# A change to a kernel

A Trainium2 kernel in Tile. Each change is traced through the code before it is run; then its result is given, and at the end why.

## The inputs

From the reference program:

~~~python
D_MODEL = 1024
BATCH = 1
SEQ = 512
DEPTH = 1
EPS = 1e-6
A_HEAD_DIM = 64
A_HEADS_PER_GROUP = 4
A_GROUPS = ((128, 1), (512, 4), (2048, 16))
A_HEADS = A_HEADS_PER_GROUP * len(A_GROUPS)
A_WIDTH = A_HEADS * A_HEAD_DIM
A_OUT = A_HEADS_PER_GROUP * A_HEAD_DIM
A_ROT_DIM = A_HEAD_DIM // 4
A_ROPE_THETA = 500000.0
B_HEADS = 8
B_NOPE = 64
B_ROPE = 32
B_QK = B_NOPE + B_ROPE
B_V = 64
B_Q_RANK = 512
B_KV_RANK = 256
B_ROPE_THETA = 10000.0
B_BLOCK = 128
B_OUT = B_HEADS * B_V
D_FF = 4 * D_MODEL
IN_A = 3 * A_WIDTH
IN_B = B_Q_RANK + B_KV_RANK + B_ROPE
IN_G = 2 * D_MODEL
IN_TOTAL = IN_A + IN_B + IN_G
CHUNK = 64
Q_BLOCK = 128
NEG_BIG = -1e30
EXP_CLIP = 60.0
D_MIX = D_MODEL
N_MIXERS = 4
GROUP_W = D_MIX // N_MIXERS
S5_CH = 16
S5_GROUPS = GROUP_W // S5_CH
S5_STATE = 64
S5_DT_MIN = 1e-3
S5_DT_MAX = 1e-1
HG_HEADS = 4
HG_DH = GROUP_W // HG_HEADS
FOX_HEADS = 4
FOX_DH = GROUP_W // FOX_HEADS
ML_HEADS = 4
ML_DH = GROUP_W // ML_HEADS
ML_CONV = 4
F32 = jnp.float32
def setup_inputs(seed=0):
    out = dict(first_inputs(seed))
    for name, value in second_inputs(seed + 1).items():
        if name != "x":
            out[name + "_2"] = value
    return out
def setup_inputs(seed=0):
    import zlib
    import numpy as np
    out = dict(_drawn_inputs(seed))
    spreads = {}
    factors = {'b_gate': 7.981,
     's5_lambda_re_2': 64.0,
     's5_c_re_2': 2.726,
     'mix_gain_2': 5.301,
     'ln_mix_pre_2': 3.481,
     'ln_mix_post_2': 4.694,
     'ln_ffn_pre_2': 4.369,
     'ln_ffn_post_2': 22.994,
     's5_b_re_2': 2.791,
     's5_b_im_2': 2.947,
     's5_c_im_2': 5.696}
    for name, (base, spread) in spreads.items():
        noise = np.random.default_rng([zlib.crc32(name.encode()), seed]).standard_normal(out[name].shape)
        drawn = base * np.exp(spread * noise) if base else spread * noise
        out[name] = jnp.asarray(drawn.astype(out[name].dtype))
    for name, factor in factors.items():
        out[name] = (out[name] * factor).astype(out[name].dtype)
    return out
~~~

## The kernel

This version passes the check below. Parts that the changes do not touch are left out, as marked.

~~~python
import math
from contextlib import ExitStack, contextmanager
import numpy as np
import concourse.bass as bass
import concourse.tile as tile
from concourse import mybir
from concourse._compat import with_exitstack
F32 = mybir.dt.float32
F32R = mybir.dt.float32r
BF16 = mybir.dt.bfloat16
U32 = mybir.dt.uint32
I32 = mybir.dt.int32
AF = mybir.ActivationFunctionType
OP = mybir.AluOpType
AX = mybir.AxisListType
D = 1024
T = 512
KD = D // 128
EPS = 1e-6
NEG = -1e30
# ... lines 21 to 24 left out
def _units():
# ... lines 26 to 29 left out
    for g in range(3):
        for nm in ("q", "k", "v"):
# ... lines 32 to 34 left out
            for h, (k0, n) in enumerate(TMK[len(c)]):
                u[f"A{nm}{g}", h] = ("w_in", rows(k0, n), c)
# ... lines 37 to 54 left out
    for m in range(8):
        for g, n in enumerate(FF1):
            u["ff2", m, g] = ("w_ff2", rows(sum(FF1[:g]), n), list(range(128 * m, 128 * m + 128)))
    for nm, c0 in (("s5u", 0), ("hq", 256), ("hf", 512), ("fq", 1280), ("fk", 1536), ("mq", 2052), ("mk", 2308)):
        for m in range(2):
            u[nm, m] = ("w_in_2", rows(0, 8), list(range(c0 + 128 * m, c0 + 128 * m + 128)))
    for nm, c0 in (("hi", 768), ("hg", 1024), ("fv", 1792), ("mv", 2564), ("mo", 2820)):
# ... lines 62 to 64 left out
        for h, (k0, n) in enumerate(TMK[len(c)]):
# ... lines 66 to 71 left out
    for m in range(8):
        for g, n in enumerate(FF2):
# ... lines 74 to 91 left out
def _perm(g):
    n = np.arange(T)
# ... lines 94 to 96 left out
def _rope(tok, theta, rot):
    half = rot // 2
    f = np.float32
    inv = f(theta) ** (-(np.arange(half, dtype=f) * f(2.0) / f(rot)))
# ... lines 101 to 103 left out
def _consts():
# ... lines 105 to 117 left out
    ms = [np.where(o, 0.0, NEG) for o in ok]
    c["mask"] = np.concatenate(ms, 1).astype(np.float32)
# ... lines 120 to 135 left out
def _hmasks():
# ... lines 137 to 139 left out
    for L in (1, 2, 4, 8, 16, 32):
        m.append((s // (2 * L) == t // (2 * L)) & ((s // L) % 2 == 0) & ((t // L) % 2 == 1))
    return np.concatenate(m, 1).astype(np.uint32)
def pack(inp):
# ... lines 144 to 155 left out
    for k, (o, n) in PV.items():
        pv[:, o:o + n] = inp[k].reshape(n, 128).T
    xT = np.ascontiguousarray(inp["x"].reshape(T, KD, 128).transpose(2, 1, 0))
# ... lines 159 to 173 left out
    put("d", np.ascontiguousarray(inp["s5_d_2"].reshape(8, 32).T))
    put("gb", np.broadcast_to(inp["gate_bias_2"][None, :], (128, 12)))
    put("conv", inp["mlstm_conv_w_2"].reshape(4, 4, 128).transpose(2, 1, 0))
    put("wglu", inp["s5_w_glu_2"].reshape(2, 128, 256).transpose(1, 0, 2))
    return {"xT": xT, "wp": wp, "pv": pv, "cst": np.ascontiguousarray(cst), "p2": p2, "hm": _hmasks()}
@with_exitstack
def program(ctx: ExitStack, tc: tile.TileContext, A, out):
    nc = tc.nc
# ... lines 182 to 188 stand in the diff
    psum = ctx.enter_context(tc.tile_pool(name="ps", bufs=1, space=bass.MemoryType.PSUM))
    dram = ctx.enter_context(tc.tile_pool(name="scr", bufs=1, space=bass.MemoryType.DRAM))
    class CTX:
        pass
    @contextmanager
    def phase(name, **bufs):
# ... lines 195 to 199 left out
    def u(nm="u", dt=F32, tag="u"):
        if tag in GLOBAL:
            return gpool.tile([128, 512], dt, name=nm, tag=tag, bufs=GLOBAL[tag])
        return CTX.up.tile([128, 512], dt, name=nm, tag=tag, bufs=CTX.bufs[tag])
    def acc():
        return psum.tile([128, 512], F32, name="acc", tag="acc", bufs=4)
    def mps():
        return psum.tile([128, 512], F32, name="mps", tag="mps", bufs=2)
    def ops():
        return psum.tile([128, 512], F32, name="ops", tag="ops", bufs=2)
    def small(n, nm="s", bufs=8, p=128):
        return CTX.sp.tile([p, n], F32, name=nm, tag=f"s{nm}", bufs=bufs)
    pv = cp.tile([128, NPV], F32, name="pv")
    nc.scalar.dma_start(out=pv, in_=A["pv"])
# ... lines 214 to 223 left out
    def wload(keys, pieces=1, between=None, eng=DVE):
        tiles = []
        for key in keys:
            _, r, c = UNITS[key]
            n = len(r) * len(c)
            new = lambda nm, dt, bufs: wpool.tile([128, 1024], dt, name=nm, tag=nm, bufs=bufs)[:, 0:n]
            tiles.append((new("wraw", F32, WB[0]), new("whi", F32R, WB[1]), new("wlo", F32R, WB[1]),
                          UOFF[key], n, len(r)))
        for p in range(pieces):
            cut = lambda n: slice(p * n // pieces, (p + 1) * n // pieces)
            for raw, hi, lo, o, n, nk in tiles:
                nc.sync.dma_start(out=raw[:, cut(n)],
                                  in_=A["wp"][o:o + 128 * n].rearrange("(p n) -> p n", p=128)[:, cut(n)])
# ... lines 237 to 244 left out
    def wunit(*key):
        return wload([key[0] if len(key) == 1 else key])[0]
    def ktiles(units, col=0, n=128):
        return [(hi[:, k, col:col + n], lo[:, k, col:col + n]) for hi, lo in units for k in range(hi.shape[1])]
    def wtile(keys, eng=DVE):
        return ktiles([wload([key], eng=eng)[0] for key in keys])
    def wrows(nm, n, eng=DVE):
        return ktiles([wload([(nm, h)], eng=eng)[0] for h in range(len(TMK[n]))], 0, n)
    def mm3(ps, w, x, first, last):
        PE.matmul(ps, lhsT=w[0], rhs=x[0], start=first, stop=False)
        PE.matmul(ps, lhsT=w[0], rhs=x[1], start=False, stop=False)
        PE.matmul(ps, lhsT=w[1], rhs=x[0], start=False, stop=last)
# ... lines 257 to 265 left out
    def last_pe():
        return next(i for i in reversed(nc.cur_bb.bb.instructions) if i.engine == mybir.EngineType.PE)
    ALL = slice(0, T)
    HALF = (slice(0, 256), slice(256, 512))
    def lin(ps, w, xs, ts=ALL, ks=None):
        n = len(xs)
        for k in ks or range(n):
            mm3(ps, w[k], (xs[k][0][:, ts], xs[k][1][:, ts]), k == 0, k == n - 1)
    def lin_fm(xs, keys, eng=DVE):
        ps = acc()
        lin(ps, wtile(keys, eng), xs)
        return ps
    @contextmanager
    def in_order(engine):
        ins = nc.cur_bb.bb.instructions
        mark = ins[-1]
        yield
        start = next(k for k in reversed(range(len(ins))) if ins[k] is mark) + 1
        prev = None
        for i in [i for i in ins[start:] if i.engine == engine]:
            if prev is not None:
                tc.add_manual_dep(i, prev.name, mybir.DependencyInfo(
                    mybir.DependencyClass.NoSync, mybir.DependencyReason.DATA), reason="in order")
            prev = i
    def woven(steps, hooks):
        with in_order(mybir.EngineType.PE):
            for i, st in enumerate(steps):
                st()
                if i + 1 in hooks:
                    hooks[i + 1]()
            for i in sorted(hooks):
                if i > len(steps):
                    hooks[i]()
    def layer(ms, keys, xs, sink, first=0, carry=None, last=0, post=None, nxt=None, ahead=(), late=None):
        n = len(xs)
        head, body, tail = ms[:first], ms[first:len(ms) - last], ms[len(ms) - last:]
# ... lines 302 to 327 stand in the diff
            if i < len(ahead):
# ... lines 329 to 335 stand in the diff
            pss = {m: acc() for m in tail}
            for m in tail:
                lin(pss[m][:, HALF[0]], ws[m], xs, HALF[0])
                sink(m, pss[m][:, HALF[0]], HALF[0])
            woven([mm(pss[m][:, HALF[1]], ws[m], k, HALF[1]) for m in tail for k in range(n)],
                  {3: lambda: post.sums(HALF[0]), 13: lambda: post.spread(HALF[0])})
            for m in tail:
                sink(m, pss[m][:, HALF[1]], HALF[1])
            post.apply(HALF[0], nxt)
    class Fill:
        def __init__(self, lag=1):
            self.plan, self.later = [], [None] * lag
        def __call__(self, n=1):
            for _ in range(n):
                f = None
                while self.plan:
                    f = next(self.plan[0], 0)
# ... lines 353 to 355 left out
                    self.plan.pop(0)
# ... lines 357 to 360 left out
    def lin_tm(ps, xs, pick, w, c0, n):
        K = len(xs)
        for k in range(K):
            wh, wl = w[k]
            xh, xl = pick(xs[k][0]), pick(xs[k][1])
            mm3(ps, (xh, xl), (wh[:, c0:c0 + n], wl[:, c0:c0 + n]), k == 0, k == K - 1)
    class SumSq:
        def __init__(self):
            self.t, self.seen, self.extra = None, set(), {}
        def add(self, src, ts=ALL, eng=None, keep=False):
# ... lines 371 to 373 left out
            if n == (0, T):
                if not self.seen:
                    self.seen = {(h.start, h.stop) for h in HALF}
                    ACT.activation(self.t, src, AF.Square)
                else:
                    for h in HALF:
# ... lines 380 to 390 left out
        def sums(self, picks=None, ts=ALL):
            ps = mps()
            if picks is None:
                parts = []
                for h in HALF:
                    if ts.start <= h.start < ts.stop:
                        for t in (0, 128):
                            parts.append([self.t[:, h.start + t:h.start + t + 128]] +
                                         [e[:, t:t + 128] for e in self.extra.get(h.start, ())])
            else:
                parts = [[p(self.t)] for p in picks]
            for i, p in enumerate(parts):
                for n, a in enumerate(p):
                    PE.matmul(ps[0:a.shape[1], i:i + 1], lhsT=a, rhs=ones[:, 0:1], start=(n == 0),
                              stop=(n == len(p) - 1))
            return ps[:, 0:len(parts)]
# ... lines 407 to 411 left out
        DVE.tensor_scalar(t.bitcast(I32), xh.bitcast(I32), 1, None, op0=OP.logical_shift_right)
# ... lines 413 to 418 left out
    def spread(r, n=4):
        ps = mps()
        for i in range(n):
            PE.matmul(ps[:, 128 * i:128 * i + 128], lhsT=r[:, i:i + 1].to_broadcast([128, 128]), rhs=ident,
                      start=True, stop=True)
        return ps
    class Post:
        def __init__(self, gk, old, new, pre=None):
            self.gk, self.old, self.new, self.pre, self.ss = gk, old, new, pre, SumSq()
            self.ys = [u("y", tag="h") for _ in range(8)]
        def sink(self, m, ps, ts, part=None):
            y = self.ys[m][:, ts]
            if part is None:
                ACT.copy(y, ps)
            else:
                DVE.tensor_tensor(y, ps, part, op=OP.add)
            self.ss.add(ps if part is None else y, ts, POOL, keep=(m == 7))
        def sums(self, ts):
            j0, n = ts.start // 128, (ts.stop - ts.start) // 128
            self.r = r = cp.tile([128, 4], F32, name="rpost", tag="rpost", bufs=4)[:, 0:n]
            sums = self.ss.sums(ts=ts)
            if self.pre is None:
                rsq(r, sums, D)
            else:
                p = self.pre[:, j0:j0 + n]
                q = cp.tile([128, 4], F32, name="rpost2", tag="rpost2", bufs=2)[:, 0:n]
                DVE.tensor_tensor(q, p, p, op=OP.mult)
                DVE.tensor_tensor(q, q, sums, op=OP.mult)
                rsq(r, q, D)
                DVE.tensor_tensor(r, r, p, op=OP.mult)
        def spread(self, ts):
            self.R = spread(self.r, 2)[:, 0:256]
        def apply(self, ts, nxt):
            ys = [y[:, ts] for y in self.ys]
            hs = []
            for m in (0, 4):
                h = gpool.tile([128, 4, 256], F32, name="hr", tag="hr", bufs=2)
                nc.sync.dma_start(out=h, in_=self.old[:, m:m + 4, ts])
                hs += [h[:, i] for i in range(4)]
            with in_order(mybir.EngineType.DVE):
                for m in range(10):
                    if m < 8:
                        DVE.tensor_tensor(ys[m], ys[m], self.R, op=OP.mult)
                    if 1 <= m < 9:
                        DVE.scalar_tensor_tensor(ys[m - 1], ys[m - 1], pvc(self.gk, m - 1), hs[m - 1],
                                                 op0=OP.mult, op1=OP.add)
                        if nxt is not None:
                            nxt.high(self.ys[m - 1], m - 1, ts)
                        else:
                            nc.sync.dma_start(out=self.new[:, m - 1, ts], in_=ys[m - 1])
                    if m >= 2 and nxt is not None:
                        nxt.low(self.ys[m - 2], m - 2, ts)
            if nxt is not None and ts.start:
                for m in range(8):
                    nc.sync.dma_start(out=self.new[:, m, :], in_=self.ys[m])
    class Pre:
        def __init__(self, gk):
            self.gk, self.ss = gk, SumSq()
            self.xs = [(u("xh", F32R, tag="xs"), u("xl", F32R, tag="xs")) for _ in range(KD)]
            self.r = cp.tile([128, 4], F32, name=f"r_{gk}")
            self.R = None
        def high(self, h, k, ts):
            ACT.activation(self.xs[k][0][:, ts], h[:, ts], AF.Copy, scale=pvc(self.gk, k))
            self.ss.add(h[:, ts], ts, POOL, keep=(k >= 6))
        def low(self, h, k, ts):
            hi, lo = self.xs[k]
            DVE.scalar_tensor_tensor(lo[:, ts], h[:, ts], pvc(self.gk, k), hi.bitcast(F32)[:, ts],
                                     op0=OP.mult, op1=OP.subtract)
        def rows(self):
            self.R = u("R")
        def sums(self, ts):
            rsq(self.r[:, ts.start // 128:ts.stop // 128], self.ss.sums(ts=ts), D)
        def spread(self, ts):
            ACT.copy(self.R[:, ts], spread(self.r[:, ts.start // 128:ts.stop // 128], 2)[:, 0:256])
    def rope(X, tab, rot, eng):
        m, h = X.shape[0:2]
        half = rot // 2
# ... lines 496 to 500 left out
        eng.tensor_tensor(t2[:, :, 0:half], X[:, :, half:rot], b(tab[:, rot:rot + half]), op=OP.mult)
        eng.tensor_tensor(t2[:, :, half:rot], X[:, :, 0:half], b(tab[:, rot + half:2 * rot]), op=OP.mult)
        eng.tensor_tensor(X, t1, t2, op=OP.add)
    def tokpick(g, j):
        if g == 0:
            return lambda a: a[:, 128 * j:128 * j + 128]
        return lambda a: a[:, j:T:4]
    def mix1(new):
# ... lines 509 to 514 left out
        xs = []
        ssx = SumSq()
        def inputs(p):
            for k in (2 * p, 2 * p + 1):
                nc.sync.dma_start(out=H[k], in_=A["xT"][:, k, :])
                xs.append(split(H[k], pvc("norm_mix_pre", k), tag="xs", nm="x"))
        NZ = 3
        ws = [ktiles([w]) for w in wload([("Bz", m) for m in range(NZ)], 4, inputs)]
        nc.sync.dma_start(out=cst, in_=A["cst"][:, 0:nr])
        nc.sync.dma_start(out=ropes, in_=A["cst"][:, nr:nm_])
        nc.gpsimd.dma_start(out=maskb, in_=A["cst"][:, nm_:nm_ + 768])
        POOL.tensor_copy(identb, ident)
        zp = [acc() for _ in range(NZ)]
        for k in range(KD):
            for m in range(NZ):
                mm3(zp[m], ws[m][k], xs[k], k == 0, k == KD - 1)
# ... lines 531 to 539 left out
        for m in range(NZ, 6):
            zsink(m, lin_fm(xs, [("Bz", m)]))
        def shpick(b):
            lo, hi = max(128 * b - 64, 0), min(128 * b + 64, T)
            return lambda a: a[:, lo:hi]
        picks = [tokpick(g, j) for g in range(2) for j in range(4)] + [shpick(b) for b in range(5)]
        rps = ssx.sums(picks)
# ... lines 547 to 550 left out
        RX = u("RX")
        ACT.copy(RX, spread(r_tm))
# ... lines 553 to 565 left out
        with in_order(mybir.EngineType.PE):
            gates, OA, OB = mixers1(xs, zs, r_tm, rho, RX, rp, maskb, shpick)
        mix = []
        for m in range(8):
# ... lines 570 to 573 left out
            pa, pb = acc(), acc()
# ... lines 575 to 579 left out
            POOL.tensor_tensor(ta, ta, tb, op=OP.add)
            mix.append(split(ta, 0.5, tag="g", nm="mx"))
        po = Post("norm_mix_post", A["xT"], new)
        pre = Pre("norm_mlp_pre")
        layer(list(range(8)), lambda m: [("out", m)], mix, po.sink, last=TAIL, post=po, nxt=pre)
        return po, pre
    def mixers1(xs, zs, r_tm, rho, RX, rp, maskb, shpick):
        fill = Fill(2)
        scr = dram.tile([3, T, 8], F32, name="scr")
        kpeT = u("kpeT")[0:32]
        QKV = {g: {} for g in range(3)}
        def proj_v(g):
# ... lines 592 to 594 left out
            for j in range(5 if g == 0 else 4):
                ps = acc()
                m = 64 if g == 0 and j in (0, 4) else 128
                lin_tm(ps[0:m, 0:n], xs, shpick(j) if g == 0 else tokpick(g, j), us, 0, n)
# ... lines 599 to 605 left out
                if g == 0:
                    kp = small(32, "kp", 3)
                    ACT.activation(kp[0:m], ps[0:m, 256:288], AF.Copy, scale=r_tm[0:m, rc:rc + 1])
                    rope(kp[0:m, None, :], rp("ropeS", j, 64)[0:m], 32, POOL)
# ... lines 610 to 614 left out
        def proj_qk(g, nm):
            us = wrows(f"A{nm}{g}", 256)
            res = QKV[g][nm] = [u(f"{nm}T", tag="g"), u(f"{nm}T", tag="g")]
            tps = {}
            for j in range(4):
                ps = acc()
                lin_tm(ps[:, 0:256], xs, tokpick(g, j), us, 0, 256)
# ... lines 622 to 625 left out
                rope(t.rearrange("p (h d) -> p h d", h=4)[:, :, 0:16], rp("ropeA", 4 * (g > 0) + j, 32), 16, POOL)
# ... lines 627 to 647 left out
        def rows_b():
            DVE.tensor_scalar(rq, rho[:, 0:4], sB, None, op0=OP.mult)
            ACT.copy(RK, spread(rho[:, 4:8]))
        def proj_qr():
            us = ktiles([wunit("uqr")], 0, 256)
            for j in range(4):
                ps = acc()
# ... lines 655 to 670 left out
        def proj_vb():
            us = ktiles([wunit("uv")], 0, 512)
            for j in range(4):
                ps = acc()
# ... lines 675 to 677 left out
        def proj_pair(p):
            w = wtile([("uq", p)])
            ps = acc()
# ... lines 681 to 687 left out
            w = wtile([("uk", p)])
            ps = acc()
# ... lines 690 to 698 left out
        class ItemA:
# ... lines 700 to 705 left out
            def blocks(self, j):
                if self.g:
                    return [(128 * j, 128, j)]
                lo, hi = max(128 * j - 64, 0), min(128 * j + 192, T)
# ... lines 710 to 713 left out
            def scores(self):
# ... lines 715 to 717 left out
                S, self.P = acc(), u("P")
                Sv, Pv = (self.view(x, 1)[:, :, :, 0, 0:W] for x in (S, self.P))
                for jj, j in enumerate(self.js):
# ... lines 721 to 729 left out
                for jj, j in enumerate(self.js):
# ... lines 731 to 737 left out
            def turn(self):
# ... lines 739 to 741 left out
                for jj, j in enumerate(self.js):
                    for a in range(2):
                        for b, (c0, w, _) in enumerate(self.blocks(j)):
# ... lines 745 to 749 left out
                else:
                    for b, (c0, w, _) in enumerate(self.blocks(self.j0)):
                        cpy(PTv[0:w, 0, :, b], tpv[0:w, 0, :, b])
            def out(self):
                g, jp, e = self.g, self.j0 // 2, self.e
                if (g, jp) not in pos:
                    pos[g, jp] = ops()
                po = pos[g, jp].rearrange("p (j h d) -> p j h d", j=2, h=4)
                PTv = self.view(self.PT, self.nb)
                for jj, j in enumerate(self.js):
                    for a in range(2):
                        h = 2 * a + e
                        for b, (c0, w, v) in enumerate(self.blocks(j)):
# ... lines 763 to 767 left out
        def weights_a():
# ... lines 769 to 771 left out
            for o, pat in enumerate(("(i p) e -> p i e", "(p i) e -> p i e")):
# ... lines 773 to 788 left out
            for (g, jp), o in OG.items():
                x = 4 * (g > 0) + 2 * jp
                ov = o.rearrange("p (j h d) -> p j h d", j=2, h=4)
                POOL.tensor_tensor(ov, ov, w[:, x:x + 2, g, :, None].to_broadcast([128, 2, 4, 64]), op=OP.mult)
        OA = []
        def combine_a():
            for a in range(2):
                ps = acc()
                for g in range(3):
                    for j in range(4):
                        dst = ps[:, 128 * j:128 * j + 128] if g == 0 else ps[:, j:T:4]
# ... lines 800 to 803 left out
        class ItemB:
            def __init__(self, p, i, e):
                self.p, self.i, self.e = p, i, e
            def scores(self):
# ... lines 808 to 810 left out
                S = acc()
# ... lines 812 to 824 left out
            def out(self):
                p, i, e = self.p, self.i, self.e
                if i == 0 and e == 0:
                    pos["b", p] = ops()
# ... lines 829 to 847 left out
        def gate(m, tag):
            w, ps = wtile([("G", m)]), acc()
            lin(ps, w, xs, ks=range(0, 4))
            yield
            lin(ps, w, xs, ks=range(4, 8))
            gt = gates[m] = u("gt", tag=tag)
            DVE.tensor_tensor(gt, ps, RX, op=OP.mult)
# ... lines 855 to 862 left out
        for g in range(3):
            fill.plan.extend([proj_v(g), proj_qk(g, "q"), proj_qk(g, "k")])
        fill.plan.extend([mixed([proj_qr(), proj_vb()], (0, 0, 1, 0, 1, 0, 1, 1)), proj_pair(0)] + [gate(m, "g") for m in order[0:2]])
# ... lines 866 to 875 left out
        for n in range(len(items) + 4):
            if n < len(items):
                if n >= 16 and (n - 16) % 8 == 0:
                    p = (n - 16) // 8
                    if p < 3:
                        fill.plan.append(proj_pair(p + 1))
                    else:
                        fill.plan.extend(gate(m, "z") for m in order[2:14])
# ... lines 884 to 902 left out
        fill.plan.extend(gate(m, "g") for m in order[14:16])
        while fill.plan:
            fill()
        return gates, OA, OB
    def groups(sizes, tiles, xs, sink, carry, down, hid, post, nxt, between=()):
# ... lines 908 to 910 left out
        for g, n in enumerate(sizes):
            ms = list(range(n0, n0 + n))
            todo = [x for m in ms[lead:] for x in tiles(m)]
            layer(todo, lambda key: [key], xs, sink, first=0 if g else HEAD, carry=carry)
            lead = 1 if g + 1 < len(sizes) else 0
            layer([x for m in range(n0 + n, n0 + n + lead) for x in tiles(m)], lambda key: [key], xs, sink)
# ... lines 917 to 919 left out
            layer(list(range(8)), lambda m: [down(m, g)], [hid[m] for m in ms],
                  lambda m, ps, ts: part(g, last, m, ps, ts), last=TAIL if last else 0, post=post, nxt=nxt)
            n0 += n
    def add_part(po):
        def sink(g, last, m, ps, ts):
            y = po.ys[m][:, ts]
            if g == 0:
                ACT.copy(y, ps)
            elif not last:
                DVE.tensor_tensor(y, ps, y, op=OP.add)
            else:
                po.sink(m, ps, ts, part=y)
        return sink
    def ffn1(carry, old, new, between):
        r2 = cp.tile([128, 4], F32, name="r2f")
        pre = carry[1]
        hid = {}
        def sink(key, ps, ts):
            m = key[1]
            if m not in hid:
                hid[m] = u("hidh", F32R, tag="hid"), u("hidl", F32R, tag="hid")
            hi, lo = (t[:, ts] for t in hid[m])
            a = u("relu")[:, ts]
            ACT.activation(a, ps, AF.Relu)
            ACT.activation(hi, a, AF.Square)
            POOL.tensor_tensor(a, a, a, op=OP.mult)
            DVE.tensor_tensor(lo, a, hi.bitcast(F32), op=OP.subtract)
        def stats():
            DVE.tensor_scalar(r2, pre.ss.sums(), 1.0 / D, EPS, op0=OP.mult, op1=OP.add)
# ... lines 949 to 952 left out
        groups(FF1, lambda m: [("ff1", m)], pre.xs, sink, carry, lambda m, g: ("ff2", m, g), hid, po, nxt,
               [stats] + between[1:])
        return po, nxt
    def cmul(re, im, ar, ai, br, bi, t, eng=POOL):
# ... lines 957 to 962 left out
    class S5:
        def scalars(self):
            n5 = P2OFF["gb"][0]
            self.p2 = p2 = CTX.cp.tile([128, n5], F32, name="p2")
            nc.scalar.dma_start(out=p2, in_=A["p2"][:, 0:n5])
# ... lines 968 to 1032 left out
        def maps(self, hb):
# ... lines 1034 to 1038 left out
            for t in VP + CP + [C0]:
                POOL.memset(t, 0.0)
            def pad(dst, i, src, neg=False):
                d = dst.rearrange("p (b i e q) -> p b i e q", b=4, i=4, e=2)
                for e in range(2):
                    r = slice(64 * e, 64 * e + 64)
                    POOL.tensor_scalar(d[r, :, i, e, :], src[r], -1.0 if neg else 1.0, 0.0, op0=OP.mult, op1=OP.add)
# ... lines 1046 to 1088 left out
            POOL.memset(self.TM[hb], 0.0)
# ... lines 1090 to 1093 left out
        def tables(self):
            f = lambda t: t.rearrange("p (b c) -> p b c", b=4)
            cur = self.ph[1]
            for hb in range(2):
                self.RH[hb] = u("rh", tag="g")
                for c in range(2):
                    self.CT[c][hb] = u("ct", tag="g")
                    POOL.memset(f(self.CT[c][hb])[:, :, 0:1], 1.0 - c)
                DVE.tensor_copy(f(self.RH[hb]), self.rho4[:, 4 * hb:4 * hb + 4, None].to_broadcast([128, 4, 128]))
                POOL.memset(f(self.RH[hb])[:, :, 0:1], 0.0)
            other = (self.nx(), self.nx())
            ts = [u("s5u", tag="s5") for _ in range(2)]
# ... lines 1106 to 1115 left out
    def mix2(carry, old, new, s5):
        o2, ow = P2OFF["gb"][0], P2OFF["wglu"][0]
        p2, wglu = CTX.cp.tile([128, ow - o2], F32, name="p2b"), u("wglu")
        nc.gpsimd.dma_start(out=p2, in_=A["p2"][:, o2:ow])
        nc.gpsimd.dma_start(out=wglu, in_=A["p2"][:, ow:ow + 512])
        causal = CTX.cp.tile([128, 128], BF16, name="causal")
        nc.gpsimd.dma_start(out=causal, in_=A["cst"][:, nm_ + 768:nm_ + 896])
        hm = u("hm", U32)[:, 0:448]
        nc.gpsimd.dma_start(out=hm, in_=A["hm"])
        one256 = CTX.cp.tile([128, 256], F32, name="one256")
        POOL.memset(one256, 1.0)
        def pc(k):
            o, n = P2OFF[k]
            return p2[:, o - o2:o - o2 + n]
        pre = carry[1]
        pre.rows()
        xs, rt, RX = pre.xs, pre.r, pre.R
        first = {}
        def first_sink(key, ps, ts):
# ... lines 1135 to 1141 stand in the diff
            Y, NC, ahead = mixers2(xs, rt, rh, RX, first, s5, p2, pc, wglu, causal, hm, one256)
        po, nxt = Post("ln_mix_post_2", old, new), Pre("ln_ffn_pre_2")
        layer(list(range(8)), lambda m: [("out2", m)], Y, po.sink, ahead=ahead, late=lambda: NC.end(1),
              last=TAIL, post=po, nxt=nxt)
        return po, nxt
    def mixers2(xs, rt, rh, RX, first, s5, p2, pc, wglu, causal, hm, one256):
        def fm(nm, m, sink, eng=DVE):
            w, ps = wtile([(nm, m)], eng), acc()
            lin(ps, w, xs, ks=range(0, 4))
            yield
            lin(ps, w, xs, ks=range(4, 8))
            sink(m, ps)
            yield
        def tm(nm, sink, n=256, eng=DVE):
            us = wrows(nm, n, eng)
            for j in range(4):
                ps = acc()
                lin_tm(ps[:, 0:n], xs, tokpick(0, j), us, 0, n)
                sink(j, ps)
                yield
        fill = Fill()
        plan = fill.plan
# ... lines 1164 to 1169 left out
        def two(nm, tag="u"):
# ... lines 1171 to 1174 left out
        ACTE = mybir.EngineType.Activation
        mark = last(ACTE)
        UB = []
        for mt in range(2):
            UB.append(u("ub", tag="h"))
            for b in range(4):
                for i in range(4):
                    (ACT.copy if i % 2 else DVE.tensor_copy)(f4(UB[mt])[32 * i:32 * i + 32, b, :],
                                                             first["s5u", mt][32 * b:32 * b + 32, i:T:4])
        def s5_in(hb):
            v = []
            for c in range(2):
                ps = ops()
# ... lines 1188 to 1197 left out
            POOL.tensor_tensor(t[0], t[0], t[1], op=OP.add)
            POOL.tensor_tensor(t[2], t[2], t[3], op=OP.subtract)
# ... lines 1200 to 1206 left out
            for x in X:
                POOL.memset(f4(x)[:, :, 0:1], 0.0)
            POOL.tensor_tensor(f4(X[0])[:, :, 1:128], f4(t[0])[:, :, 0:127], f4(t[2])[:, :, 0:127], op=OP.subtract)
            POOL.tensor_tensor(f4(X[1])[:, :, 1:128], f4(t[1])[:, :, 0:127], f4(t[3])[:, :, 0:127], op=OP.add)
            return X
        gf = []
        def s5_out(hb, X):
            ps = ops()
# ... lines 1215 to 1220 left out
            for b in range(4):
                for i in range(4):
                    ACT.activation(gf[hb][32 * b:32 * b + 32, i:T:4],
                                   ps[32 * i:32 * i + 32, 128 * b:128 * b + 128], AF.Gelu_apprx_tanh)
        ya, ssa = [], SumSq()
        def s5_glu():
            wg = wglu.rearrange("p (k n) -> p k n", k=2)
            for m in range(2):
                ps = ops()
# ... lines 1230 to 1236 left out
        def s5_norm():
            r = small(4, "r5", 1)
            rsq(r, ssa.sums(), 4 * 256)
            return r
        def s5_end(r):
            RA = spread(r)
# ... lines 1243 to 1249 left out
        def lower_bounds():
            lbt = CTX.cp.tile([128, 6], F32, name="lbt")
            lg = pvc("hgrn_lb_logits_2", 0, 2)
            DVE.tensor_tensor(lbt[:, 0:2], lg, lg, op=OP.subtract)
            ACT.activation(lbt[:, 0:2], lbt[:, 0:2], AF.Exp)
            DVE.reciprocal(lbt[:, 2:4], lbt[:, 0:2])
            DVE.tensor_tensor(lbt[:, 0:2], lbt[:, 0:2], lbt[:, 2:4], op=OP.mult)
            DVE.tensor_tensor(lbt[:, 2:4], lbt[:, 0:2], lbt[:, 0:2], op=OP.subtract)
            DVE.tensor_scalar(lbt[:, 2:4], lbt[:, 2:4], 0.0, None, op0=OP.max)
# ... lines 1259 to 1264 stand in the diff
            ACT.activation(l1, z, AF.Abs)
            ACT.activation(l1, l1, AF.Exp, scale=-1.0)
            ACT.activation(l1, l1, AF.Ln, bias=1.0)
            DVE.tensor_scalar(w, z, -1.0, 60.0, op0=OP.mult, op1=OP.min)
            ACT.activation(w, w, AF.Exp)
            ACT.activation(w, w, AF.Ln, scale=lb[:, m:m + 1], bias=1.0)
            POOL.tensor_tensor(w, w, l1, op=OP.subtract)
# ... lines 1272 to 1275 left out
            hk[m] = l1
            hf[m] = w
        def hscan(m, seg):
            b = u("hb")
            for t0 in range(0, T, seg):
                DVE.tensor_tensor_scan(b[:, t0:t0 + seg], one256[:, 0:seg], hf[m][:, t0:t0 + seg], 0.0,
                                       op0=OP.mult, op1=OP.add)
            return b
        def coarse(m):
            b64[m] = hscan(m, 64)
            for L in (256, 128, 64):
                n = T // (2 * L)
                v4 = lambda a: a.rearrange("p (n s l) -> p n s l", n=n, s=2)
                b = b64[m] if L == 64 else hscan(m, L)
                E = u("hE", tag="h") if L == 64 else b
                b4, e4 = v4(b), v4(E)
                end = CTX.sp.tile([128, 4], F32, name="end", tag="end", bufs=3)[:, 0:n]
                DVE.tensor_copy(end, b4[:, :, 0, L - 1])
                POOL.tensor_tensor(e4[:, :, 0], b4[:, :, 0], end[:, :, None].to_broadcast([128, n, L]),
                                   op=OP.subtract)
# ... lines 1296 to 1301 stand in the diff
            ACT.activation(HV[j], ps[:, 0:256], AF.Copy, scale=rt[:, j:j + 1])
            DVE.scalar_tensor_tensor(G[:, j, :], ps[:, 256:268], rt[:, j:j + 1], pc("gb"), op0=OP.mult, op1=OP.add)
        LS2 = CTX.cp.tile([128, 4, 12], F32, name="LS2")
        CB = CTX.cp.tile([128, 4, 8], F32, name="CB")
        EM = CTX.cp.tile([128, 4, 4], F32, name="EM")
        def gates_log():
            LS = CTX.cp.tile([128, 4, 12], F32, name="LS")
# ... lines 1309 to 1312 left out
        def gates_1():
# ... lines 1314 to 1319 left out
            POOL.memset(FC, 0.0)
# ... lines 1321 to 1335 left out
                PE.transpose(cps[0:4, 128 * i:128 * i + 128], CB[:, i, 0:4], ident)
            cs, cm = u("cs")[0:4], u("cm")[0:4]
            ACT.copy(cs, cps[0:4])
            DVE.tensor_tensor_scan(cm, cs, cs, 0.0, op0=OP.max, op1=OP.max)
            return cm
        def gates_3(cm):
            cmt = mps()
# ... lines 1343 to 1358 stand in the diff
                a, b = two("sg", "h")
                SGt.extend(a)
                SG.extend(b)
            th = u("hth")[:, 0:256]
            ACT.activation(th, ps[:, 0:256], AF.Tanh, scale=rh[:, j:j + 1])
            DVE.scalar_tensor_tensor(SG[j], th, 1.0, ps[:, 0:256], op0=OP.add, op1=OP.mult)
        def conv(half, lst):
            def sink(m, ps):
                z, y = u("cz", tag="g"), u("cy", tag="g")
                DVE.tensor_tensor(z, ps, RX, op=OP.mult)
                cw = lambda i: pc("conv")[:, 4 * (2 * half + m) + i:4 * (2 * half + m) + i + 1]
                ACT.activation(y, z, AF.Copy, scale=cw(3))
                for d in range(1, 4):
                    DVE.scalar_tensor_tensor(y[:, d:T], z[:, 0:T - d], cw(3 - d), y[:, d:T], op0=OP.mult, op1=OP.add)
                ACT.activation(z, y, AF.Tanh, scale=0.5)
                DVE.scalar_tensor_tensor(y, z, 1.0, y, op0=OP.add, op1=OP.mult)
                lst.append(y)
            return sink
        mq, mk = [], []
        MV = [CTX.sp.tile([128, 4, 65], F32, name="mv", tag="mv", bufs=4) for _ in range(4)]
        def mv_sink(j, ps):
            POOL.memset(MV[j][:, :, 64:65], 1.0)
# ... lines 1381 to 1383 left out
        def mo_sink(j, ps):
            if not SO:
                a, b = two("so")
                SOt.extend(a)
                SO.extend(b)
            ACT.activation(SO[j], ps[:, 0:256], AF.Tanh, scale=rh[:, j:j + 1])
        fqk = {}
        def fox_sink(nm):
            r1, r2, sg, sc = {"fq": (64, 96, 1.0, 0.125), "fk": (96, 64, -1.0, 1.0)}[nm]
            def sink(m, ps):
                for e in range(2):
                    h = 2 * m + e
                    rr = slice(64 * e, 64 * e + 64)
                    t = u("f" + nm, tag="g")
                    POOL.memset(t[64:97], 0.0)
                    DVE.scalar_tensor_tensor(t[0:64], ps[rr], sc, RX[rr], op0=OP.mult, op1=OP.mult)
                    ACT.activation(t[r1:r1 + 1], Frow[32 * h:32 * h + 1], AF.Copy, scale=sg)
                    POOL.memset(t[r2:r2 + 1], 1.0)
                    fqk[nm, h] = t
            return sink
        FV = []
        def fv_sink(j, ps):
            if not FV:
                FV.extend(two("fvv", "g")[1])
# ... lines 1408 to 1413 left out
        def s256_scores():
            ts = {}
            for e in range(2):
                rr = slice(64 * e, 64 * e + 64)
                for s in range(2):
                    ps = acc()
                    for m in range(2):
                        PE.matmul(ps[:, 256 * m:256 * m + 256], lhsT=EX[256, m][rr, 128 * s:128 * s + 128],
                                  rhs=EX[256, m][rr, 256:512], start=True, stop=True)
# ... lines 1423 to 1432 left out
        def s128_scores():
            ts = []
            for e in range(2):
                rr = slice(64 * e, 64 * e + 64)
                ps = acc()
                for m in range(2):
                    for n in range(2):
                        PE.matmul(ps[:, 256 * m + 128 * n:256 * m + 128 * n + 128],
                                  lhsT=EX[128, m][rr, 256 * n:256 * n + 128],
                                  rhs=EX[128, m][rr, 256 * n + 128:256 * n + 256], start=True, stop=True)
# ... lines 1443 to 1453 left out
        def s64_scores():
            for e in range(2):
                rr = slice(64 * e, 64 * e + 64)
                ps = acc()
                for m in range(2):
                    for j in range(4):
                        PE.matmul(ps[0:64, 256 * m + 64 * j:256 * m + 64 * j + 64],
                                  lhsT=EX[64, m][rr, 128 * j:128 * j + 64],
                                  rhs=EX[64, m][rr, 128 * j + 64:128 * j + 128], start=True, stop=True)
# ... lines 1463 to 1467 left out
        def diag_mm(ops_, mask):
            for e in range(2):
                rr = slice(64 * e, 64 * e + 64)
                ps = acc()
# ... lines 1472 to 1484 left out
        def level(L):
            o_ = []
            for m in range(2):
                n = T // (2 * L)
                E = u("hE", tag="h")
                v3 = lambda a: a.rearrange("p (n l) -> p n l", n=n)
                v4 = lambda a: a.rearrange("p (n s l) -> p n s l", n=n, s=2)
                ref = v4(b64[m])[:, :, 0, L - 1:L].to_broadcast([128, n, 2 * L])
                POOL.tensor_tensor(v3(E), v3(b64[m]), ref, op=OP.subtract)
                e4 = v4(E)
                ACT.activation(e4[:, :, 0], e4[:, :, 0], AF.Exp, scale=-1.0)
                ACT.activation(e4[:, :, 1], e4[:, :, 1], AF.Exp)
                DVE.tensor_tensor(e4[:, :, 0], e4[:, :, 0], v4(hk[m])[:, :, 0], op=OP.mult)
                DVE.tensor_tensor(e4[:, :, 1], e4[:, :, 1], v4(hq[m])[:, :, 1], op=OP.mult)
                o_.append((E, E))
            return o_
        class Headnorm:
# ... lines 1502 to 1519 left out
            def end(self, i):
# ... lines 1521 to 1525 left out
                for a in range(2):
                    g = pvc("mix_gain_2", self.gi + a)
                    hi, lo = (x[:, HALF[i]] for x in self.res[a])
# ... lines 1529 to 1537 left out
        def d_scores(h, ncm, blocks, ST):
            m, e = h // 2, h % 2
            rr = slice(64 * e, 64 * e + 64)
            for i in blocks:
                t0, n = 128 * i, T - 128 * i
                ps = acc()
                PE.matmul(ps[:, 0:n], lhsT=mk[m][rr, t0:t0 + 128], rhs=mq[m][rr, t0:T], start=True, stop=True)
                E = u("mE", tag="h" if i % 2 else "u")
# ... lines 1546 to 1548 left out
                if n > 128:
                    ACT.activation(E[:, 128:n], ncm[:, t0 + 128:T], AF.Exp, bias=c)
                DVE.scalar_tensor_tensor(E[:, 0:n], ps[:, 0:n], 0.125 * 0.25, E[:, 0:n], op0=OP.mult, op1=OP.mult)
                POOL.affine_select(out=E[:, 0:128], in_=E[:, 0:128], pattern=[[1, 128]], compare_op=OP.is_ge,
# ... lines 1553 to 1570 left out
        def c_scores(i, h, P, fl):
# ... lines 1572 to 1574 left out
            S = acc()
# ... lines 1576 to 1589 left out
        def c_out(i, h, PT, po):
            if h == 0:
                po[i] = ops()
            for kt in range(i + 1):
                PE.matmul(po[i][:, 64 * h:64 * h + 64], lhsT=PT[i, h][:, 128 * kt:128 * kt + 128],
                          rhs=FV[kt][:, 64 * h:64 * h + 64], start=(kt == 0), stop=(kt == i))
        def c_end(i, po, fl, FOj):
            DVE.reciprocal(fl[i], fl[i])
            DVE.tensor_tensor(FOj[i].rearrange("p (h d) -> p h d", h=4),
# ... lines 1599 to 1605 stand in the diff
        plan.extend([fm("fq", m, fox_sink("fq")) for m in range(2)] + [fm("fk", m, fox_sink("fk")) for m in range(2)])
        plan.append(tm("fv", fv_sink))
        fill(2)
        X0 = s5_in(0)
        with tc.issue_after(mark):
            sets = nc.scalar.preload_act_table_set("natural_log_exp_and_others")
        with tc.issue_after(sets.ins):
# ... lines 1613 to 1637 left out
        po = [ops(), ops()]
# ... lines 1639 to 1652 left out
        diag_mm([(hk[m], hq[m]) for m in range(2)], 0)
        for li, L in enumerate((1, 2, 4, 8, 16, 32)):
            fill(2 if li < 2 else 1)
            diag_mm(level(L), li + 1)
# ... lines 1657 to 1675 left out
        half = CTX.cp.tile([128, 4], F32, name="half")
        POOL.memset(half, 0.5)
        ncm = d_rows(0)
        fill(1)
        for n in range(5):
# ... lines 1681 to 1689 left out
            if n:
                if n % 2:
                    dpo = [ops(), ops()]
# ... lines 1693 to 1697 left out
        ND = Headnorm(MO, lambda o, i: DVE.scalar_tensor_tensor(o, SOt[i], 1.0, o, op0=OP.add, op1=OP.mult),
                      half, 6, "yd")
        ND.part(0)
        ND.part(1)
        while len(plan) > 1:
# ... lines 1703 to 1707 left out
        def out_ahead(m):
            w, ps = wtile([("out2", m)]), acc()
# ... lines 1710 to 1715 left out
        for n in range(len(items) + 4):
            if n < len(items):
                c_scores(*items[n], P, cfl)
            elif n == len(items):
                plan.extend(out_ahead(m) for m in range(4))
# ... lines 1721 to 1735 left out
        while plan:
            fill(1)
        return Y, NC, ahead
    def ffn2(carry, old, new):
        pre = carry[1]
        pre.rows()
        R = pre.R
        hid, sil = {}, {}
        def sink(key, ps, ts):
            nm, m = key
            if nm == "gate":
                if m not in sil:
                    sil[m] = u("sil")
                a = sil[m][:, ts]
                DVE.tensor_tensor(a, ps, R[:, ts], op=OP.mult)
                ACT.activation(a, a, AF.Silu)
                return
            if m not in hid:
                hid[m] = u("hidh", F32R, tag="g"), u("hidl", F32R, tag="g")
            hi, lo = (t[:, ts] for t in hid[m])
            a = sil[m][:, ts]
            DVE.tensor_tensor(a, a, ps, op=OP.mult)
            ACT.copy(hi, a)
            DVE.tensor_tensor(lo, a, hi.bitcast(F32), op=OP.subtract)
        po = Post("ln_ffn_post_2", old, new, pre.r)
        groups(FF2, lambda m: [("gate", m), ("up", m)], pre.xs, sink, carry, lambda m, g: ("down", m, g), hid, po, None)
        po.sums(HALF[1])
        po.spread(HALF[1])
        po.apply(HALF[1], None)
    hd = [dram.tile([128, KD, T], F32, name=f"hd{i}") for i in range(3)]
    with phase("m1", u=9, z=12):
        carry = mix1(hd[0])
    s5 = S5()
    with phase("f1", u=3, hid=14, s5=6):
        carry = ffn1(carry, hd[0], hd[1], [s5.scalars, lambda: s5.maps(0), lambda: s5.maps(1), s5.tables])
    with phase("m2", u=19):
        carry = mix2(carry, hd[1], hd[2], s5)
    with phase("f2", u=6):
        ffn2(carry, hd[2], out)
def kernel(**inputs):
# ... lines 1776 to 1781 left out
    o = nc.dram_tensor("out_0_dram", (128, KD, T), F32, kind="ExternalOutput").ap()
# ... lines 1783 to 1786 left out
    return np.ascontiguousarray(got.transpose(2, 1, 0).reshape(1, T, D))
~~~

## The check

Each version is built for the chip and then run in the instruction-level simulator with its race detector on. The run must end, and the outputs must be finite and agree with the reference within bounds. A version can fail by a data race, a semaphore race, a deadlock, NaN or inf, wrong values, a read of memory that it has not written, or a refusal by the build. The simulator fills memory that was never written with NaN and refuses most reads of bytes that still belong to an earlier tile. Tile gives a tile its slot at its first write; tiles of one tag take their slots in the order in which the code first writes them, while other ready work may be reordered; a deadlock over slots is found when the kernel is built.

## Change 1, to the kernel above

~~~diff
--- before.py
+++ after.py
@@ -182,7 +182,7 @@
     PE, ACT, DVE, POOL = nc.tensor, nc.scalar, nc.vector, nc.gpsimd
     GLOBAL = {"xs": 16, "h": 8, "g": 18}
     WB = (3, 5)
-    HEAD, TAIL = 3, 4
+    HEAD, TAIL = 6, 3
     cp = ctx.enter_context(tc.tile_pool(name="cst", bufs=1))
     wpool = ctx.enter_context(tc.tile_pool(name="w", bufs=1))
     gpool = ctx.enter_context(tc.tile_pool(name="glob", bufs=1))
@@ -302,26 +302,38 @@
         mm = lambda ps, w, k, ts: lambda: mm3(ps, w[k], (xs[k][0][:, ts], xs[k][1][:, ts]), k == 0, k == n - 1)
         if head:
             before, pre = carry
-            ws = {m: wtile(keys(m), POOL) for m in head}
-            pss = {m: acc() for m in head}
-            for h, ts in enumerate(HALF):
-                hooks = {6: lambda: before.sums(HALF[1]), 23: lambda: before.spread(HALF[1])}
-                if h:
-                    hooks = {3: lambda: pre.sums(HALF[0]), 13: lambda: pre.spread(HALF[0])} if pre.R else {}
-                woven([mm(pss[m][:, ts], ws[m], k, ts) for k in range(n) for m in head], hooks)
-                if not h:
-                    before.apply(HALF[1], pre)
-                if h or not pre.R:
-                    for m in head:
-                        sink(m, pss[m][:, HALF[0 if pre.R else h]], HALF[0 if pre.R else h])
-            if pre.R:
-                ps, w = ops(), wtile(keys(body[0]), POOL)
-                woven([mm(ps, w, k, ALL) for k in range(n)],
-                      {3: lambda: pre.sums(HALF[1]), 7: lambda: pre.spread(HALF[1])})
-                for m in head:
-                    sink(m, pss[m][:, HALF[1]], HALF[1])
-                sink(body[0], ps, ALL)
-                body = body[1:]
+            A, B = head[:len(head) // 2], head[len(head) // 2:]
+            half = lambda i: (ops if i in spare else acc)()[:, 0:256]
+            spare = (4, 5, 10, 11)
+            with in_order(mybir.EngineType.PE):
+                ps, ws = {}, {}
+                def run(ms, h, fresh, steps, hooks):
+                    for m in ms:
+                        if fresh:
+                            ws[m] = wtile(keys(m), POOL)
+                        ps[m, h] = half(len(ps))
+                    for i, (k, m) in enumerate(steps):
+                        mm(ps[m, h], ws[m], k, HALF[h])()
+                        if i + 1 in hooks:
+                            hooks[i + 1]()
+                def sinks(ms, h):
+                    for m in ms:
+                        sink(m, ps[m, h], HALF[h])
+                by_k = lambda ms: [(k, m) for k in range(n) for m in ms]
+                by_m = lambda ms: [(k, m) for m in ms for k in range(n)]
+                run(A, 0, True, by_k(A), {2: lambda: before.sums(HALF[1]), 20: lambda: before.spread(HALF[1])})
+                before.apply(HALF[1], pre)
+                if not pre.R:
+                    sinks(A, 0)
+                run(B, 0, True, by_m(B), {3: lambda: pre.sums(HALF[0]), 13: lambda: pre.spread(HALF[0])}
+                    if pre.R else {})
+                sinks(head if pre.R else B, 0)
+                run(B, 1, False, by_k(B), {})
+                if not pre.R:
+                    sinks(B, 1)
+                run(A, 1, True, by_m(A), {3: lambda: pre.sums(HALF[1]), 13: lambda: pre.spread(HALF[1])}
+                    if pre.R else {})
+                sinks(head if pre.R else A, 1)
         if late is not None:
             late()
         for i, m in enumerate(body):
@@ -329,7 +341,7 @@
                 ps, w = ahead[i]
                 lin(ps, w, xs, ks=range(n - 2, n))
             else:
-                ps = lin_fm(xs, keys(m), POOL if head and i < 2 else DVE)
+                ps = lin_fm(xs, keys(m))
             sink(m, ps, ALL)
         if tail:
             ws = {m: wtile(keys(m)) for m in tail}
@@ -1135,7 +1147,8 @@
             if key not in first:
                 first[key] = u(key[0])
             DVE.tensor_tensor(first[key][:, ts], ps, RX[:, ts], op=OP.mult)
-        layer([("s5u", 0), ("s5u", 1), ("hf", 0), ("hf", 1)], lambda key: [key], xs, first_sink, first=3, carry=carry)
+        layer([(nm, m) for nm in ("s5u", "hf", "hq") for m in range(2)], lambda key: [key], xs, first_sink,
+              first=HEAD, carry=carry)
         rh = CTX.cp.tile([128, 4], F32, name="rh2")
         DVE.tensor_scalar(rh, rt, 0.5, None, op0=OP.mult)
         with in_order(mybir.EngineType.PE):
@@ -1259,6 +1272,7 @@
             DVE.tensor_scalar(lbt[:, 4:6], lbt[:, 2:4], -1.0, 1.0, op0=OP.mult, op1=OP.add)
             return lbt[:, 2:4], lbt[:, 4:6]
         hk, hf, b64, EX = [None] * 2, [None] * 2, [None] * 2, {}
+        hq = [first["hq", m] for m in range(2)]
         def decay(m):
             z = first["hf", m]
             l1, w = u("hl1"), u("hw")
@@ -1296,6 +1310,8 @@
                 ACT.activation(e4[:, :, 0], e4[:, :, 0], AF.Exp, scale=-1.0)
                 ACT.activation(e4[:, :, 1], b4[:, :, 1], AF.Exp)
                 EX[L, m] = E
+                DVE.tensor_tensor(e4[:, :, 0], e4[:, :, 0], v4(hk[m])[:, :, 0], op=OP.mult)
+                DVE.tensor_tensor(e4[:, :, 1], e4[:, :, 1], v4(hq[m])[:, :, 1], op=OP.mult)
         G = CTX.cp.tile([128, 4, 12], F32, name="G")
         _, HV = two("hv", "g")
         def hi_sink(j, ps):
@@ -1343,16 +1359,6 @@
             for i in range(4):
                 PE.transpose(cmt[:, 4 * i:4 * i + 4], cm[:, 128 * i:128 * i + 128], ident[0:4, 0:4])
             DVE.tensor_tensor(EM, cmt[:, 0:16].rearrange("p (i h) -> p i h", i=4), CB[:, :, 4:8], op=OP.add)
-        hq = [None, None]
-        def hq_sink(m, ps):
-            hq[m] = u("hq")
-            DVE.tensor_tensor(hq[m], ps, RX, op=OP.mult)
-            for L in (256, 128, 64):
-                n = T // (2 * L)
-                e4 = EX[L, m].rearrange("p (n s l) -> p n s l", n=n, s=2)
-                v4 = lambda a: a.rearrange("p (n s l) -> p n s l", n=n, s=2)
-                DVE.tensor_tensor(e4[:, :, 0], e4[:, :, 0], v4(hk[m])[:, :, 0], op=OP.mult)
-                DVE.tensor_tensor(e4[:, :, 1], e4[:, :, 1], v4(hq[m])[:, :, 1], op=OP.mult)
         SG, SGt = [], []
         def hg_sink(j, ps):
             if not SG:
@@ -1599,7 +1605,6 @@
                               po[i][:, 0:256].rearrange("p (h d) -> p h d", h=4),
                               fl[i][:, :, None].to_broadcast([128, 4, 64]), op=OP.mult)
         plan.append(tm("hi", hi_sink, 268, POOL))
-        plan.extend(fm("hq", m, hq_sink, POOL) for m in range(2))
         plan.append(tm("hg", hg_sink, 256, POOL))
         plan.extend([fm("mq", m, conv(0, mq)) for m in range(2)] + [fm("mk", m, conv(1, mk)) for m in range(2)])
         plan.extend([tm("mv", mv_sink), tm("mo", mo_sink)])
~~~

### Trace

1. Hunks in order.
 - `HEAD, TAIL = 6, 3`: head and tail lengths of `layer`.
 - `layer` head: three-key groups A and B, half-width tiles from `acc` (4 banks) and `ops` (2), one PE chain, A's weights loaded twice (`whi`/`wlo`, 5 slots; `wraw`, 3).
 - `layer` body: `lin_fm(xs, keys(m))`, splitting engine only.
 - `mix2`: six head keys, hq added, in `first` tiles (tag `u`, 19 slots).
 - `hq = [first["hq", m] ...]` ahead of `decay`.
 - `coarse`: two DVE multiplies into `EX`.
 - `hq_sink` removed, and its two `fm` entries leave the plan.

2. PSUM in the head, six keys. `half(len(ps))` counts 0..11, and `spare = (4, 5, 10, 11)` is bound before `half` is called. A half 0: 0,1,2 in `acc`. B half 0: 3 in `acc`, 4,5 in `ops`. `acc` is then full with 0..3. B half 1: 6,7,8 in `acc`; A half 1: 9 in `acc`, 10,11 in `ops`. Does 6 find a bank? With `pre.R`, `sinks(head if pre.R else B, 0)` is written before `run(B, 1, ...)`, so 0..5 have their last readers earlier in code. Tiles 6..9 replace 0..3, and 10,11 replace 4,5. At the end 6..9 and 10,11 fill exactly 4 + 2 banks until `sinks(..., 1)`.

3. Without `pre.R` (ffn1): `sinks(A, 0)` frees 0..2 before B, `sinks(B, 0)` frees 3..5, and `sinks(B, 1)` frees 6..8 before A half 1. Every claim again follows the releases in code order, so no cycle forms.

4. Does the sink for A half 0 wait on something PE issues behind a blocked matmul? It needs `RX[:, HALF[0]]`, from `pre.spread(HALF[0])` at step 13 of B half 0. That run needs only tiles 3,4,5, whose banks are free. The PE chain reaches the spread before tile 6 is needed.

5. `mps` has two slots: `before.sums` (1), `before.spread` (2, held as `before.R`), `pre.sums` (3), `pre.spread` (4). Slot 1 is released by `rsq` or, where `before` has its own `pre`, by the DVE multiply ahead of it; slot 2 by `before.apply(HALF[1], pre)`, written before run B. `pre.sums(HALF[1])` and its spread then follow the ACT copy into `R`. All in code order.

6. Weights. A takes whi 1..3, B takes 4..6 in five slots. The sixth reuses an A slot; is A's weight still wanted? `run(A, 1, True, ...)` loads A afresh, so the old A tiles end with run A half 0. Tiles 7,8,9 need an A slot or a B slot, and B's last use is `run(B, 1, False, ...)`, earlier in code. It holds.

7. Hooks. `run` fires a hook only when `i + 1 in hooks`; `woven` also ran leftovers. A with three keys and eight k gives 24 steps, so 2 and 20 fire; in B and A half 1, 3 and 13 fire. With a head shorter than six, A would have two keys, 16 steps, and `before.spread(HALF[1])` would be skipped, leaving `before.R` stale from half 0. mix2 passes exactly six keys. ffn2 passes two per hidden tile, so three in its first group suffice. ffn1 passes `FF1[0]` keys, and `FF1` is left out. `hid=14` holds seven hidden pairs; a non-last group of six plus the one in advance uses exactly that, which suggests but does not prove six.

8. Half 1 data: `xs[k][..][:, HALF[1]]` is written by `before.apply(HALF[1], pre)`, placed before any half 1 matmul. `pre.sums(HALF[0])` uses squares added by the tail's `post.apply(HALF[0], nxt)`. Each half group has its own bank, so `start` on one clears no other group's bits; the Trainium skill puts the cleared region at one bank and the written quadrants.

9. Names in `layer`: `A` is now local, shadowing the DRAM dictionary, but `layer` never indexes that dictionary; `wload` sees the outer `A`. `ps` and `ws` are rebound only after the head's closures have run.

10. Sinks with halves: `first_sink` multiplies 256 columns of PSUM by SBUF `RX[:, ts]`, one PSUM input on DVE, legal. In ffn2 the order gate0, up0, gate1, up1, gate2, up2 puts `sil[m]` before its reader; three `sil` plus `R` is four of six `u` slots. In ffn1 six hidden pairs use 12 of 14.

11. Tail of three: body is now five. In mix2's last layer, `ahead` is built with `out_ahead(m) for m in range(4)`, so a fifth body entry goes through `lin_fm`; the `ahead` banks have been read by their sinks by then. Tail hooks go through `woven`, which still runs leftovers if the last group is small. `post.sums(HALF[0])` follows all eight half 0 sinks.

12. hq values. Old: `hq = ps * RX` then multiplies into `EX`. New: `first["hq", m]` is the same product, written before `mixers2`. In `coarse`, `hk[m]` comes from `decay`, which also yields the `hf[m]` that `hscan` reads. The multiplies follow both Exp activations on the same `e4`, for L = 256, 128 and 64. For L = 64, E is a separate tile, so `b64` stays clean for `level`. The scores read `EX` after either version's multiplies. Both DVE operands lie in SBUF and start at partition 0.

13. `u` slots in phase m2: hq's two tiles now live from the start. At the old `hq_sink` the visible live set was R, hm, wglu, two hk, two hf, two b64, four EX (13), plus two hq: 15 of 19, the same as now at that point. Earlier, R, hm, wglu and six `first` make nine; S5's temporaries there are in left-out lines, so that total cannot be formed.

14. Plan shift: hi is first, then formerly hq's four steps. Everything behind runs about four fills earlier: hg, conv, mv, mo, then fq/fk, whose sink reads `Frow`, and fv. No sink reads hq. Is `Frow` written by then? fq starts only after hi, hg, mq, mk, mv and mo, about 24 steps; the call that writes `Frow` is in left-out lines. Of the printed tiles, tag `g` then carries at most 8 fqk, 4 conv results, 2 FV and perhaps 2 HV: 16 of 18, with those of left-out lines not counted.

15. Weighing. The printed PSUM, weight and `mps` claims all close in code order, and the arithmetic of hq is unchanged. The riskiest new access is `acc` tile 6, closed by `sinks(head if pre.R else B, 0)` ahead of `run(B, 1, ...)`. Residual risks are a first FFN group under six (stale `before.R`, wrong values) and slot pressure in left-out lines (deadlock). The forecast is a pass.

Verdict before the run: it passes the check (chance of passing: 71 in 100).

### Result

The version passed the check.

## Why change 1 passed

A near version deadlocked:

~~~text
DeadlockException: Deadlock detected!
Tile hr_11567 (needed by I-11568, InstDMACopy from kernel.py::467) is waiting for a slot of tag 'hr' (without tag= or offset=, a tile's tag is its name) of pool 'glob' (bufs=2); all of that tag's slots are held by hr_11373, hr_11375.
Tile acc_8423 (needed by I-8476, InstMatmult from kernel.py::254) is waiting for a slot of tag 'acc' (without tag= or offset=, a tile's tag is its name) of pool 'ps' (bufs=4); all of that tag's slots are held by acc_8335, acc_8336, acc_8337, acc_8416.
[cut]
~~~

From that version to this one:

~~~diff
--- before.py
+++ after.py
@@ -304,5 +304,6 @@
             before, pre = carry
             A, B = head[:len(head) // 2], head[len(head) // 2:]
-            half = lambda m, i: ((ops if i > 3 else acc)()[:, 0:256])
+            half = lambda i: (ops if i in spare else acc)()[:, 0:256]
+            spare = (4, 5, 10, 11)
             with in_order(mybir.EngineType.PE):
                 ps, ws = {}, {}
@@ -311,5 +312,5 @@
                         if fresh:
                             ws[m] = wtile(keys(m), POOL)
-                        ps[m, h] = half(m, head.index(m) if h == 0 else 0)
+                        ps[m, h] = half(len(ps))
                     for i, (k, m) in enumerate(steps):
                         mm(ps[m, h], ws[m], k, HALF[h])()
@@ -327,5 +328,5 @@
                 run(B, 0, True, by_m(B), {3: lambda: pre.sums(HALF[0]), 13: lambda: pre.spread(HALF[0])}
                     if pre.R else {})
-                sinks(A + B if pre.R else B, 0)
+                sinks(head if pre.R else B, 0)
                 run(B, 1, False, by_k(B), {})
                 if not pre.R:
@@ -333,5 +334,5 @@
                 run(A, 1, True, by_m(A), {3: lambda: pre.sums(HALF[1]), 13: lambda: pre.spread(HALF[1])}
                     if pre.R else {})
-                sinks(B + A if pre.R else A, 1)
+                sinks(head if pre.R else A, 1)
         if late is not None:
             late()
~~~

The riskiest place is the second half of a six-key head with `pre.R`: all six half 1 tiles stay open until `sinks(head if pre.R else A, 1)`. That sink multiplies by `R[:, HALF[1]]`, which `pre.spread(HALF[1])` produces only at matmul step 13 of the last `run`. So the tiles first written before that spread, 6 to 10, must fit without any release. `half(len(ps))` with `spare = (4, 5, 10, 11)` puts 6, 7, 8, 9 in `acc` (bufs=4) and 10, 11 in `ops` (bufs=2), which fits exactly. The earlier six are sunk before `run(B, 1, False, ...)`.

The near version called `half(m, head.index(m) if h == 0 else 0)`, so every half 1 tile came from `acc`: six tiles for four slots. Its message fits: `acc_8335`, `acc_8336`, `acc_8337` are likely B's three, `acc_8416` A's first, and `acc_8423` A's second. With `by_m(A)` that tile is first written at step 9, before the spread at 13 in the chained PE order, and the sinks that would free a slot need that spread. The `hr` wait is likely a consequence downstream. The rule comes from the code (bufs, `in_order`) and the message.

On a chip. No chip run of this version is shown, and a pass in the simulator leaves that open.

The trace in hindsight. Step 2 decided it: its count of 6..9 in `acc` and 10, 11 in `ops`, held "until `sinks(..., 1)`", is what the near version lacked. Step 15 names tile 6 as riskiest; the near run broke at the tile counted 10.

Step 7 is loose: "With a head shorter than six, A would have two keys, 16 steps" holds for heads of four or five; a head of three gives `len(head) // 2`, one key and 8 steps.

Step 13 overcounts: it holds both `hf` tiles live at the old `hq_sink`, but their only printed reader is `hscan` inside `coarse`, which ends before `hq_sink` reads that `m`'s `EX`; without them the printed count is 13 of 19, so its conclusion stands.

Steps 7, 13 and 14 rested on left-out lines: the size of `FF1[0]`, S5's temporaries, and the call that writes `Frow`. The pass settles for the simulator that none of these broke the run or its values.

To carry over. When a PE-ordered head holds several PSUM accumulators open, count the tiles per tag that must coexist before the sink's own scale factor is produced later in that order, in each half separately.
